# A change to a kernel

A Trainium2 kernel in raw Bass. Each change is traced through the code before it is run; then its result is given, and at the end why.

## The inputs

From the reference program:

~~~python
D_MODEL = 1024
BATCH = 1
SEQ = 256
DEPTH = 1
DEC_BATCH = 1
DEC_SEQ = 64
PAST_LEN = 128
CHUNK = 64
QBLOCK = 128
GLA_HEADS = 4
GLA_DK = D_MODEL // 8
GLA_DV = D_MODEL // 4
GLA_LOW_RANK = 16
GLA_TAU = 16.0
SB_HEADS = 16
SB_DH = D_MODEL // SB_HEADS
N_GROUPS = 4
EXPERTS_PER_GROUP = 8
N_EXPERTS = N_GROUPS * EXPERTS_PER_GROUP
TOP_K_IN_GROUP = 2
EXPERT_FF = D_MODEL // 2
DEEPNORM_ALPHA = (2.0 * DEPTH) ** 0.25
DEEPNORM_BETA = (8.0 * DEPTH) ** -0.25
LN_EPS = 1e-5
GLA_QK = GLA_HEADS * GLA_DK
GLA_V = GLA_HEADS * GLA_DV
SB_W = SB_HEADS * SB_DH
IN_SPLITS = (GLA_QK, GLA_QK, GLA_V, GLA_V, GLA_LOW_RANK, SB_W, SB_W, SB_W, D_MODEL, D_MODEL)
IN_WIDTH = sum(IN_SPLITS)
IN_OFFSETS = tuple(int(o) for o in np.cumsum(IN_SPLITS)[:-1])
kernel_name = "streaming_gla_stickbreak_hmoe"
~~~

The reference program's inputs, by name, type and shape:

~~~text
x_prompt: float32 [1, 256, 1024]
x_sample: float32 [1, 64, 1024]
cache_sb_k: float32 [1, 1, 128, 16, 64]
cache_sb_v: float32 [1, 1, 128, 16, 64]
state_gla: float32 [1, 1, 4, 128, 256]
c_prompt: float32 [1, 1024]
c_sample: float32 [1, 1024]
w_cond: float32 [1, 1024, 6144]
b_cond: float32 [1, 6144]
w_in: float32 [1, 1024, 8208]
w_gla_a2: float32 [1, 16, 512]
b_gla_a: float32 [1, 512]
gla_norm_g: float32 [1, 4, 256]
w_branch_a: float32 [1, 1024, 1024]
w_branch_b: float32 [1, 1024, 1024]
w_out: float32 [1, 1024, 1024]
ln1_g: float32 [1, 1024]
ln1_b: float32 [1, 1024]
w_group: float32 [1, 1024, 4]
b_group: float32 [1, 4]
w_router: float32 [1, 1024, 32]
b_router: float32 [1, 32]
w_exp_gate: float32 [1, 32, 1024, 512]
w_exp_up: float32 [1, 32, 1024, 512]
w_exp_down: float32 [1, 32, 512, 1024]
ln2_g: float32 [1, 1024]
ln2_b: float32 [1, 1024]
~~~

## The kernel

This version passes the check below. Parts that the changes do not touch are left out, as marked.

~~~python
from contextlib import ExitStack
import concourse.bass as bass
from concourse import mybir
F32 = mybir.dt.float32
F32R = mybir.dt.float32r
BF16 = mybir.dt.bfloat16
I32 = mybir.dt.int32
ALU = mybir.AluOpType
ACT = mybir.ActivationFunctionType
AXX = mybir.AxisListType.X
P = 128
D = 1024
KT = D // P
SEQ, DSEQ, PAST = 256, 64, 128
T = SEQ + DSEQ
TR = (128, 128, 64)
TC = (slice(0, 128), slice(128, 256), slice(256, 320))
GH, DK, DV = 4, 128, 256
SH, SD = 16, 64
RANK = 16
NG, EPG = 4, 8
E = NG * EPG
# ... lines 23 to 25 left out
ALPHA = 2.0 ** 0.25
# ... lines 27 to 30 left out
SLOTS = 64
OVER = (2 * T) // SLOTS
ROUNDS = -(-T // SLOTS) - 1
CB = 512
CW = KT * CB
# ... lines 36 to 38 left out
LAST_ORDER = (0, 2, 1)
# ... lines 40 to 46 left out
def projection_groups():
# ... lines 48 to 52 left out
    def cond(c, slot=None):
        chunk("cond", c * CB, slot)
# ... lines 55 to 60 left out
    def project(name, i, matrix, first, engine="act"):
# ... lines 62 to 68 left out
    for n, c in enumerate(COND_ORDER):
# ... lines 70 to 91 left out
    for c in range(2):
        chunk("out", c * CB, OUT_SLOTS[c])
# ... lines 94 to 98 left out
PROJ_BANKS = 3
PROJECTIONS = [n for n, g in enumerate(GROUPS) if g[0] not in EXTRA + ("lra", "out")]
# ... lines 101 to 104 left out
def build(nc, a, out):
    ctx = ExitStack()
    with ctx:
# ... lines 108 to 111 left out
        ident = sb("ident", [P, P])
# ... lines 113 to 119 left out
        slot_iota = sb("slot_iota", [P, 2 * SLOTS])
        iota_i = sb("iota_i", [P, SLOTS], I32)
# ... lines 122 to 127 left out
        x_iota = sb("x_iota", [P, OVER])
# ... lines 129 to 140 left out
        w_lo = [sb(f"w_lo{i}", [P, KT, CB], F32R, s0_) for i in range(DENSE_RING)]
        w_hi = sb("w_hi", [P, KT, CB], F32R, s0_)
# ... lines 143 to 151 left out
        va = sb("va", [P, 3, D], F32, s1)
# ... lines 153 to 161 left out
        out_lo = [sb(f"out_lo{i}", [P, KT, CB], F32R, s1_) for i in range(2)]
        s1_.close()
        h_hi = sb("h_hi", [P, KT, T], F32R, s1)
        on = sb("on", [P, 3, D], F32, s1)
# ... lines 166 to 170 left out
        cv = sb("cv", [P, D], F32, s1)
        s1_ = ExitStack()
        w_lo.append(sb("w_lo2", [P, KT, CB], F32R, s1_))
# ... lines 174 to 179 left out
        vb = sb("vb", [P, 3, D], F32, s1)
# ... lines 181 to 220 left out
        kbtok = sb("kbtok", [P, 3, D], F32, s2)
# ... lines 222 to 230 left out
        x1 = sb("x1", [P, 3, D])
        hf = sb("hf", [P, 3, D])
        x2n = hf
        gf_rows = sb("gf_rows", [P, 2, D])
# ... lines 235 to 249 left out
        pick = sb("pick", [P, OVER])
        plan_i = sb("plan_i", [1, 2 * OVER + 1], I32)
        first_slot = sb("first_slot", [P, OVER])
        onehot = sb("onehot", [P, 3, 2 * SLOTS])
# ... lines 254 to 256 left out
        sidx = [sb(f"sidx{i}", [P, 2], I32) for i in range(6)]
        s4 = ExitStack()
        ln1 = sb("ln1", [P, 2, D], F32, s4)
        s4.close()
        xrow = [sb(f"xrow{i}", [P, CB]) for i in range(3)]
        xg = hf[:, 1, 0:CB].rearrange("p (q c s) -> p q c s", q=4, c=2)
        gs = hf[:, 0, 0:FF]
        xg_first = gf_rows[:, 0, 0:CB].rearrange("p (q c s) -> p q c s", q=4, c=2)
        gs_first = gf_rows[:, 0, CB:CB + FF]
        ystage = [sb(f"ystage{i}", [P, CB]) for i in range(3)]
# ... lines 267 to 272 stand in the diff
        gm_rows = gf_rows
        comb = [ring[3 + t // 2][:, (t % 2) * 2 * D:(t % 2 + 1) * 2 * D] for t in range(3)]
        ln2 = ring[5][:, 0:2 * D].rearrange("p (a d) -> p a d", a=2)
        ybuf = nc.dram_tensor("expert_rows", [4 * T, CB], F32, kind="Internal").ap()
        hbuf = nc.dram_tensor("expert_inputs", [2 * T, CB], F32, kind="Internal").ap()
        bank = [ctx.enter_context(nc.psum_tensor(f"bank{i}", [P, 512], F32)) for i in range(8)]
        names = """const_ready rows_in x_in lra_in misc_in vecs_in x1_in cols_t silu_ready mod_ready xn_ready xn_t xt_ready
            h_dve h_act h_pool hi_ready lo_ready lra_hi lra_lo h_moved ob_hi_ready ob_lo_ready cond_in
            proj_ready taken_act taken_dve xla_ps la_ready b_ps b_ready dec_ready exp_ready pd_ready lev_ps
            lev_taken lev_added kd_ready ke_ready ke_t ket_ready st_ps st_ready qe_ready go_ps go_ready ck_t
            ck_ready z_ready l_ready sp_ready rest_ready w_ready o_ready o_taken kb_t kb_tok on_ready on_t
            wo_hi wo_lo oa_ready oa_hi_ready oa_lo_ready sig_ready m_ready m_hi_ready m_lo_ready norm_ready
# ... lines 285 to 291 stand in the diff
        chunk_in = [sem(f"chunk_in{i}") for i in range(RING + 1)]
        class Chain:
            def __init__(self, eng, s):
                self.eng, self.s, self.n = eng, s, 0
            def add(self, ins):
                self.n += 1
                return ins.then_inc(self.s, 1)
            def done(self):
                self.eng.wait_ge(self.s, self.n)
        def consumed(i):
            return S["proj_ready"], max(n for n, g in enumerate(GROUPS) if g[3] == i) + 1
# ... lines 303 to 308 left out
        def expert_use(s, turn):
            before = sum(c[2] == s for c in DENSE) if s != COND_SLOT else 0
            return 16 * (before + turn + 1)
        USES = [len(range(b, E, 3)) for b in range(3)]
        SRC = {"cond": a["w_cond"][0], "in": a["w_in"][0], "ba": a["w_branch_a"][0], "bb": a["w_branch_b"][0],
               "out": a["w_out"][0]}
        def out_piece(q):
            c, cols_ = q // 4, slice(q % 4 * P, q % 4 * P + P)
# ... lines 317 to 321 left out
        def _(sp):
            def expert_chunk(e, q, slot):
                s = chunk_in[slot]
                dst = ring[slot]
                if q < 2:
                    w = (a["w_exp_gate"], a["w_exp_up"])[q][0]
                    src = w[bass.ds(e, 1)].rearrange("e (p k) n -> p (e k n)", k=KT)
                    sp.dma_start(dst[:, :], src).then_inc(s, 16)
                else:
                    src = a["w_exp_down"][0][bass.ds(e, 1)].rearrange("e (p f) n -> p (e f n)", f=FT)
# ... lines 332 to 345 left out
            for i in sorted(range(ND), key=freed):
# ... lines 347 to 356 left out
                src = SRC[name].rearrange("(k p) n -> p k n", p=P)[:, :, c0:c0 + CB]
# ... lines 358 to 373 left out
            half = CW // 2
            for h, (freed_by, landed) in enumerate(((S["half_ps"], (S["half_in"],) * 2), (S["gu_ps"], chunk_in[0:2]))):
                sp.wait_ge(freed_by, 1)
                for q in range(2):
                    src = (a["w_exp_gate"], a["w_exp_up"])[q][0][3].rearrange("(p k) n -> p (k n)", k=KT)
                    sp.dma_start(ring[q][:, h * half:h * half + half], src[:, h * half:h * half + half])\
# ... lines 380 to 394 left out
            n_over = sp.value_load(plan_i[0:1, 2 * OVER:2 * OVER + 1], min_val=0, max_val=OVER)
            with sp.If(n_over > 0):
                with sp.Fori(0, n_over) as i:
                    e = sp.value_load(plan_i[0:1, bass.ds(i, 1)], min_val=0, max_val=E - 1)
# ... lines 399 to 405 left out
        def _(pool):
# ... lines 407 to 411 left out
            ch.add(pool.memset(ident[:, :], 0.0))
# ... lines 413 to 416 left out
            select(ident[:, :], [[-1, P]], 0, 1, 1.0, ALU.not_equal)
# ... lines 418 to 446 left out
            for c in range(2):
                iota(slot_iota[:, c * SLOTS:(c + 1) * SLOTS], SLOTS, [[1, SLOTS]], -int(FAR), 0)
# ... lines 449 to 455 left out
            ch.add(pool.memset(half_base[0:SLOTS, :], 2.0 * SKIP))
            ch.done()
            ch.add(pool.memset(half_base[SLOTS:P, :], 2.0 * SKIP + 1.0))
            iota(x_iota[:, :], OVER, [[1, OVER]], 0, 0)
            for j in range(ROUNDS):
                ch.done()
                lo, hi = E * j, E * j + E
                ch.add(pool.memset(q_iota[lo:hi, 1:2], float(SLOTS * (j + 1))))
# ... lines 464 to 469 left out
            def rest(upto):
                while rests[0] < min(upto, len(PROJECTIONS)):
                    n = rests[0]
                    slot, c = DENSE[GROUPS[PROJECTIONS[n]][3]][2], slice((n % 4) * P, (n % 4 + 1) * P)
# ... lines 474 to 504 left out
            pool.dma_start(x1[:, 0:2, :], a["x_prompt"][0].rearrange("(t p) d -> p t d", p=P)).then_inc(S["x1_in"], 16)
            pool.dma_start(x1[0:64, 2, :], a["x_sample"][0]).then_inc(S["x1_in"], 16)
# ... lines 507 to 515 left out
            def gather(n, r, b, before):
                pool.wait_ge(S["sidx_ready"], n + 1)
                if before:
                    pool.wait_ge(S["xg_t"], n - 2)
                if not isinstance(n, int):
                    pool.sem_inc(S["pool_passed"], 1)
                pool.indirect_dma_start(out=xrow[b][:, :], out_offset=None, in_=hbuf[:, :],
                                        in_offset=bass.IndirectOffsetOnAxis(ap=sidx[r][:, 1:2], axis=0),
                                        bounds_check=2 * T - 1, oob_is_err=False).then_inc(S[f"gathered{b}"], 16)
            def scatter(n, r, b):
                pool.wait_ge(S["ys_ready"], n + 1)
                if not isinstance(n, int):
                    pool.sem_inc(S["pool_passed"], 1)
                pool.indirect_dma_start(out=ybuf[:, :], out_offset=bass.IndirectOffsetOnAxis(ap=sidx[r][:, 0:1], axis=0),
                                        in_=ystage[b][:, :], in_offset=None, bounds_check=4 * T - 1,
                                        oob_is_err=False).then_inc(S[f"scattered{b}"], 16)
            pool.wait_ge(S["norm_ready"], 3)
            for b in range(1, 3):
                ch.add(pool.memset(xrow[b][:, :], 0.0))
            ch.done()
            pool.wait_ge(S["hf_out"], 48)
            gather(1, 1, 1, False)
            gather(2, 2, 2, False)
            scatter(0, 0, 0)
            with pool.Fori(0, (E - 3) // 6) as it:
                for r in range(1, 7):
                    gather(it * 6 + (r + 2), (r + 2) % 6, (r + 2) % 3, True)
                    scatter(it * 6 + r, r % 6, r % 3)
# ... lines 544 to 572 stand in the diff
            X = nc.scalar
            act.dma_start(xt[:, 0:2, :], a["x_prompt"][0].rearrange("(t p) d -> p t d", p=P)).then_inc(S["x_in"], 16)
            act.dma_start(xt[0:64, 2, :], a["x_sample"][0]).then_inc(S["x_in"], 16)
            act.wait_ge(S["const_ready"], 1)
            act.dma_start(w_lra[:, :, :], a["w_in"][0].rearrange("(k p) n -> p k n", p=P)[:, :, 3072:3088]).then_inc(S["lra_in"], 16)
            act.dma_start(wa2[0:RANK, :], a["w_gla_a2"][0]).then_inc(S["lra_in"], 16)
            act.dma_start(wa2[RANK:RANK + 1, :], a["b_gla_a"]).then_inc(S["lra_in"], 16)
            act.wait_ge(S["cols_t"], 1)
            X.activation(silu_c[:, :, 0:2], bank[7][:, 0:16].rearrange("p (g k) -> p k g", g=2), ACT.Silu).then_inc(S["silu_ready"], 1)
            g = [0]
            def take(name, i):
# ... lines 584 to 587 left out
                if name == "cr":
                    ins = X.activation(crow[:, :], src[:, 0:P], ACT.Copy)
                elif name == "ct":
                    ins = X.activation(mod[:, 4 * i:4 * i + 4, :], src[:, 0:P].rearrange("p (m c) -> p m c", c=32)[:, :, 0:2],
                                       ACT.Copy)
                elif name == "lra":
                    ins = X.activation(lraT[0:RANK, :], src[0:RANK, 0:T], ACT.Copy)
                elif name == "qa":
                    ins = X.activation(qa[:, i, :], src[:, 0:T], ACT.Copy, scale=DK ** -0.5)
                elif name == "qb":
                    ins = X.activation(qb[:, i, :], src[:, 0:T], ACT.Copy, scale=SD ** -0.5)
                elif name == "ka":
                    ins = X.activation(ka[:, i, :], src[:, 0:T], ACT.Copy)
                elif name == "kb":
                    ins = X.activation(kb[:, i, 0:T], src[:, 0:T], ACT.Copy)
                elif name in ("va", "vb"):
                    ins = X.activation(vtmp[i % 2], src[:, 0:T], ACT.Copy)
                elif name in ("vat", "vbt"):
                    dst = va if name == "vat" else vb
                    X.activation(dst[:, 0:2, i * P:i * P + P], src[:, 0:2 * P].rearrange("p (t d) -> p t d", t=2), ACT.Copy)
                    ins = X.activation(dst[0:64, 2, i * P:i * P + P], src[0:64, 2 * P:3 * P], ACT.Copy)
                else:
                    dst = {"ga": ga, "gta": gta, "gtb": gtb}[name]
                    ins = X.activation(dst[:, i, :], src[:, 0:T], ACT.Copy)
                ins.then_inc(S["taken_act"], 1)
# ... lines 613 to 629 left out
            X.activation(w_lra_hi[:, :, :], w_lra[:, :, :], ACT.Copy).then_inc(S["lra_hi"], 1)
            def modulate(k):
                for g_, c in ((0, slice(0, SEQ)), (1, slice(SEQ, T))):
                    ch.add(X.activation(htmp[k][:, c], htmp[k][:, c], ACT.Identity, bias=mod[:, k, g_:g_ + 1],
                                        scale=mod[:, KT + k, g_:g_ + 1]))
                ch.done()
                X.activation(h_hi[:, k, :], htmp[k], ACT.Copy).then_inc(S["h_act"], 1)
# ... lines 637 to 645 left out
            def high(n):
# ... lines 647 to 649 left out
                c = slice((n % 4) * P, (n % 4 + 1) * P)
# ... lines 651 to 654 left out
                X.activation(w_hi[:, :, c], raw[:, :, c], ACT.Copy).then_inc(S["hi_ready"], 1)
# ... lines 656 to 659 left out
            act.dma_start(ck[1][:, :], a["cache_sb_k"][0, 0].rearrange("s h d -> s (h d)")[:, 512:D]).then_inc(S["misc_in"], 16)
# ... lines 661 to 669 left out
            for t in range(3):
                ch.add(X.activation(la[0:TR[t], t, :], la[0:TR[t], t, :], ACT.Exp, scale=-1.0))
# ... lines 672 to 684 left out
            for i, (name, j) in enumerate(second):
# ... lines 686 to 689 left out
                if i == 19:
                    act.wait_ge(S["lev_ps"], LEVELS + 1)
                    for h in range(GH):
                        X.activation(pd[0][:, h, 0:SEQ], bt[:, h, 0:SEQ], ACT.Exp, scale=-1.0, bias=bt[:, h, SEQ - 1:SEQ])
                        X.activation(pd[0][:, h, SEQ:T], bt[:, h, SEQ:T], ACT.Exp, scale=-1.0, bias=bt[:, h, T - 1:T])
# ... lines 695 to 709 left out
            def soft_exp(j):
# ... lines 711 to 716 left out
                for b in ab:
                    ch.add(X.activation(b[:, :], b[:, :], ACT.Exp, scale=-1.0))
# ... lines 719 to 744 left out
            for j in range(KT):
                act.wait_ge(S["o_taken"], j + 1)
                X.activation(ob_hi[:, j, :], obT[:, j, :], ACT.Copy).then_inc(S["ob_hi_ready"], 1)
# ... lines 748 to 753 left out
            for j in range(KT):
# ... lines 755 to 757 left out
                X.activation(oa_hi[:, j, :], ga[:, j, :], ACT.Copy).then_inc(S["oa_hi_ready"], 1)
# ... lines 759 to 761 left out
            def high_out(q):
# ... lines 763 to 765 left out
                X.activation(hi, raw, ACT.Copy).then_inc(S["wo_hi"], 1)
            for j in range(KT):
# ... lines 768 to 774 left out
                X.activation(m_hi[:, j, :], gta[:, j, :], ACT.Copy).then_inc(S["m_hi_ready"], 1)
            high_out(7)
            def modulated(t, c):
                g_, m = t // 2, TR[t]
                act.wait_ge(S["norm_t"], 2 * t + c + 1)
                for j in range(4):
                    k = 4 * c + j
                    last = X.activation(h2T[:, k, TC[t]], bank[NORM_BANKS[t][c]][:, j * P:j * P + m], ACT.Identity,
                                        bias=mod[:, 24 + k, g_:g_ + 1], scale=mod[:, 32 + k, g_:g_ + 1])
                last.then_inc(S["h2_act"], 1)
            def modulated_rows(n):
                t, c = divmod(n, 2)
                act.wait_ge(S["hb_t"], n + 1)
                dst = hf[0:TR[t], t, :].rearrange("r (b p q) -> r p b q", b=2, q=4)[:, 64 * c:64 * c + 64]
                X.activation(dst, bank[ROW_BANKS[n % 3]][0:TR[t], :].rearrange("r (p b q) -> r p b q", b=2, q=4), ACT.Copy)\
                    .then_inc(S["hb_ready"], 1)
                if c:
                    act.wait_ge(S["hb_ready"], n + 1)
                    act.dma_start(hbuf[2 * P * t:2 * P * t + 2 * TR[t], :].rearrange("(p c) d -> p (c d)", c=2),
                                  hf[0:TR[t], t, :]).then_inc(S["hf_out"], 16)
# ... lines 795 to 797 left out
            for n, i in enumerate((0, 3, 1, 4)):
# ... lines 799 to 814 left out
            def silu(n, gs=gs):
                act.wait_ge(S["gu_ps"], n + 1)
                X.activation(gs[SLOTS:P, :], bank[1][0:SLOTS, :], ACT.Silu).then_inc(S["gs_ready"], 1)
            act.wait_ge(S["first_ps"], 1)
            X.activation(xrow[0][:, :], bank[2][:, :], ACT.Copy).then_inc(S["first_in"], 1)
            for n in range(4):
                g_, c = divmod(n, 2)
                for i in range(4):
                    last = X.activation(gate_diag[n][:, i * P:i * P + P], ident[:, :], ACT.Copy,
                                        scale=mod[:, 40 + 4 * c + i, g_:g_ + 1])
                last.then_inc(S["gate_in"], 1)
            act.wait_ge(S["gate_ps"], 1)
            X.activation(gate_base, bank[0][:, :], ACT.Copy).then_inc(S["gate_copied"], 1)
            silu(0, gs_first)
            act.wait_ge(S["hf_out"], 48)
            for e in range(1, 3):
                silu(e)
            with act.Fori(0, (E - 7) // 3) as it:
                for r in range(3, 6):
# ... lines 834 to 842 stand in the diff
            with act.If(n_over > 0):
                with act.Fori(0, n_over) as i:
                    silu(i + E)
                act.nop()
            with act.Else():
                act.nop()
            X.activation(rstd[:, 11:12], mv[:, 11, 1:2], ACT.Sqrt, bias=eps_col[:, 0:1])
            for i, t in enumerate(LAST_ORDER):
                act.wait_ge(S["nrm_sum"], 9 + i)
                deviation(t, 1)
            for i, t in enumerate(LAST_ORDER):
                act.wait_ge(S["fin_ready"], i + 1)
                dst = out["y_prompt"][0][t * P:t * P + P, :] if t < 2 else out["y_sample"][0]
                act.dma_start(dst, x1[0:TR[t], t, :]).then_inc(S["stored"], 16)
            act.wait_ge(S["stored"], 16 * 5)
        @block.tensor
        def _(pe):
# ... lines 860 to 870 left out
            nc.tensor.transpose(bank[7][:, 0:72], rows[0:72, :], ident[0:72, 0:72]).then_inc(S["cols_t"], 1)
# ... lines 872 to 878 left out
            def close(ins):
                g[0] += 1
                ins.then_inc(S["proj_ready"], 1)
# ... lines 882 to 884 left out
            def cond_rows(idle=0):
                b = free_bank()
                for _ in range(idle):
                    mm(b[:, 0:P], ident[:, :], ident[:, :], start=True, stop=True)
                w = chunk()
                for k in range(KT):
                    for m in range(4):
                        last = mm(b[32 * m:32 * m + 32, 0:P], silu_c[:, k, :], w[:, k, m * P:m * P + P], start=(k == 0),
                                  stop=(k == KT - 1), skip_group_check=True)
                close(last)
            def cond_turn():
# ... lines 896 to 898 left out
                close(nc.tensor.transpose(b[:, 0:P], crow[:, :], ident[:, :]))
# ... lines 900 to 903 left out
            def value_turn(name, i):
                pe.wait_ge(S["taken_act"], taken_count(group_index(name[:2], i), "act"))
                b = free_bank()
                for t in range(3):
                    last = nc.tensor.transpose(b[0:TR[t], t * P:t * P + P], vtmp[i % 2][:, TC[t]], ident[:, :])
# ... lines 909 to 913 left out
            for k in range(KT):
                for t in range(2):
                    c = (k % 2) * SEQ + t * P
                    last = nc.tensor.transpose(bank[3 + k // 2][:, c:c + P], xn[:, t, k * P:k * P + P], ident[:, :])
                if k % 2:
                    last.then_inc(S["xn_t"], 1)
            for k in range(KT):
                c = (k % 2) * SEQ + (k // 2) * DSEQ
                last = nc.tensor.transpose(bank[7][:, c:c + DSEQ], xn[0:DSEQ, 2, k * P:k * P + P], ident[0:DSEQ, 0:DSEQ])
# ... lines 923 to 938 left out
            def feat(x_hi, x_lo, ready=None):
# ... lines 940 to 942 left out
                close(three(b[:, 0:T], slice((n % 4) * P, (n % 4 + 1) * P), w_hi, w_lo_of[DENSE[GROUPS[g[0]][3]][2]], x_hi, x_lo,
# ... lines 944 to 947 left out
            close(three(b[0:RANK, 0:T], slice(0, RANK), w_lra_hi, w_lra_lo, h_hi, h_lo1, first=True))
# ... lines 949 to 953 left out
            for t in range(4):
                if t < 3:
                    mm(bank[3 + t][0:TR[t], :], lraT[0:RANK + 1, TC[t]], wa2[0:RANK + 1, :], start=True, stop=True)\
# ... lines 957 to 962 left out
            for h in range(GH):
                b = bank[3 + h]
                hs = slice(h * DK, h * DK + DK)
                mm(b[:, 0:SEQ], la[:, 0, hs], tri_tau[:, :], start=True, stop=False, skip_group_check=True)
                mm(b[:, 128:SEQ], la[:, 1, hs], tri_tau[:, 0:P], start=False, stop=True, skip_group_check=True)
                mm(b[:, SEQ:T], la[0:64, 2, hs], tri_tau[0:64, 0:64], start=False, stop=True, skip_group_check=True)\
# ... lines 969 to 972 left out
            def level(n):
# ... lines 974 to 978 left out
                if n == LEVELS:
                    for h in range(GH):
                        last = mm(bank[6][:, h * P:h * P + P], lhs[:, h, TC[0]], rhs[:, h, TC[1]], start=True, stop=True)
# ... lines 982 to 985 left out
                for h in range(GH):
                    for t in range(2):
                        last = mm(bank[3 + t][:, h * P:h * P + P], lhs[:, h, TC[t]], rhs[:, h, TC[t]], start=True, stop=True)
# ... lines 989 to 1000 left out
            for t in range(3):
                n = TR[t]
                for h in range(GH):
                    last = nc.tensor.transpose(bank[3 + t][0:n, h * P:h * P + P], ke[:, h, TC[t]], ident[:, :])
                last.then_inc(S["ke_t"], 1)
            pe.wait_ge(S["misc_in"], 64)
            for j in range(KT):
                last = nc.tensor.transpose(bank[6 + j // 4][:, (j % 4) * P:(j % 4 + 1) * P],
                                           ck[j // 4][:, (j % 4) * P:(j % 4 + 1) * P], ident[:, :])
# ... lines 1010 to 1012 left out
            for p in range(2):
                b = bank[6 + p]
                for h in (2 * p, 2 * p + 1):
                    c = slice((h % 2) * DV, (h % 2 + 1) * DV)
                    hv = slice(h * DV, h * DV + DV)
# ... lines 1018 to 1020 left out
            for p in range(2):
                b = bank[3 + p]
                for h in (2 * p, 2 * p + 1):
                    c = slice((h % 2) * DV, (h % 2 + 1) * DV)
# ... lines 1025 to 1028 left out
            for n in range(6):
# ... lines 1030 to 1037 left out
                for h in (2 * p, 2 * p + 1):
                    c = slice((h % 2) * DV, (h % 2 + 1) * DV)
                    hv = slice(h * DV, h * DV + DV)
# ... lines 1041 to 1049 left out
            def scores(j):
                heads = [(bank[4 + h % 4], slice(64 * (h % 2), 64 * (h % 2) + 64)) for h in (2 * j, 2 * j + 1)]
# ... lines 1052 to 1055 left out
                for z, r in heads:
                    mm(z[:, :], ident_b[:, :], mask_sb[:, :], start=True, stop=False, skip_group_check=True)
                for z, r in heads:
                    mm(z[:, 0:256], kb[r, j, 0:128], qb[r, j, 0:256], start=False, stop=False, skip_group_check=True)
                for z, r in heads:
                    mm(z[:, 256:384], kb[r, j, 128:256], qb[r, j, 128:256], start=False, stop=False, skip_group_check=True)
                for z, r in heads:
                    mm(z[:, 384:448], ckT[r, j, :], qb[r, j, SEQ:T], start=False, stop=False, skip_group_check=True)
                for z, r in heads:
                    mm(z[:, 448:512], kb[r, j, SEQ:T + 64], qb[r, j, SEQ:T], start=False, stop=True, skip_group_check=True)\
# ... lines 1066 to 1075 left out
            def attend(j):
# ... lines 1077 to 1084 left out
                for r, hd, w in heads:
                    mm(b[r, 0:256], vb[:, 0, hd], w[:, 0:256], start=True, stop=False, skip_group_check=True)
                for r, hd, w in heads:
                    mm(b[r, 128:256], vb[:, 1, hd], w[:, 256:384], start=False, stop=True, skip_group_check=True)
                for r, hd, w in heads:
                    mm(b[r, 256:T], cv[:, hd], w[:, 384:448], start=False, stop=False, skip_group_check=True)
                for r, hd, w in heads:
                    last = mm(b[r, 256:T], vb[:, 2, hd], w[:, 448:512], start=False, stop=True, skip_group_check=True)
# ... lines 1093 to 1108 left out
            def turn_keys(n):
# ... lines 1110 to 1115 left out
                for j in range(4):
                    last = nc.tensor.transpose(b[0:TR[t], j * P:j * P + P], kb[:, 4 * c + j, TC[t]], ident[:, :])
# ... lines 1118 to 1127 left out
            for i in range(KT):
# ... lines 1129 to 1140 left out
                for t in range(3):
                    n = TR[t]
                    last = nc.tensor.transpose(bank[3 + i % 2][:, TC[t]], on[0:n, t, i * P:i * P + P], ident[0:n, 0:n])
# ... lines 1144 to 1148 left out
            for n in range(6):
# ... lines 1150 to 1153 left out
                for k in range(KT):
                    if n == 0:
                        pe.wait_ge(S["m_lo_ready"], k + 1)
                    mm(b, m_hi[:, k, TC[t]], out_hi[c][:, k, :], start=(k == 0), stop=False)
                    mm(b, m_lo[:, k, TC[t]], out_hi[c][:, k, :], start=False, stop=False)
                    last = mm(b, m_hi[:, k, TC[t]], out_lo[c][:, k, :], start=False, stop=(k == KT - 1))
                close(last)
            def turn_modulated(n):
# ... lines 1162 to 1165 left out
                for j in range(4):
                    last = nc.tensor.transpose(b[0:TR[t], j * P:j * P + P], h2T[:, 4 * c + j, TC[t]], ident[:, :])
                last.then_inc(S["hb_t"], 1)
            def turn_norm(t):
# ... lines 1170 to 1173 left out
                for c in range(2):
                    for j in range(4):
                        k = 4 * c + j
                        last = nc.tensor.transpose(bank[NORM_BANKS[t][c]][:, j * P:j * P + m],
                                                   x2n[0:m, t, k * P:k * P + P], ident[0:m, 0:m])
                    last.then_inc(S["norm_t"], 1)
            def logits(t):
                for k in range(KT):
                    last = mm(bank[0][0:TR[t], 40 * t:40 * t + NG + E], h2T[:, k, TC[t]], w_route[:, k, :], start=(k == 0),
                              stop=(k == KT - 1), skip_group_check=True)
# ... lines 1184 to 1202 left out
            def first_rows():
                pe.wait_ge(S["hb_ready"], 6)
                pe.wait_ge(S["onehot_ready"], 1)
                for t in range(3):
                    m = TR[t]
                    for c in range(2):
                        last = mm(bank[2][64 * c:64 * c + 64, :], onehot[0:m, t, 0:SLOTS], hf[0:m, t, c * CB:c * CB + CB],
                                  start=(t == 0), stop=(t == 2), skip_group_check=True)
                last.then_inc(S["first_ps"], 1)
            def index(n):
                pe.wait_ge(S["onehot_ready"], n + 1)
                pe.wait_ge(S["vcol_ready"], n + 1)
                if not isinstance(n, int) or n:
                    pe.wait_ge(S["sidx_ready"], n)
                for t in range(3):
                    m = TR[t]
                    last = mm(bank[5][:, 0:4], onehot[0:m, t, :], vcol[0:m, t, :], start=(t == 0), stop=(t == 2))
                last.then_inc(S["index_ps"], 1)
# ... lines 1221 to 1236 left out
            def turn_rows(n, b, uses):
# ... lines 1238 to 1241 left out
                if not isinstance(n, int):
                    pe.sem_inc(S["pe_passed"], 1)
                quarters = xrow[b][:, :].rearrange("r (p q) -> r q p", q=4)
                for q in range(4):
                    last = nc.tensor.transpose(bank[2][:, q * P:q * P + P], quarters[:, q, :], ident[:, :])
                last.then_inc(S["xg_t"], 1)
            def gate_up(n, s, turn, xg=xg, ks=range(KT)):
                pe.wait_ge(S["xg_ready"], n + 1)
                pe.wait_ge(chunk_in[s], turn(s))
                pe.wait_ge(chunk_in[s + 1], turn(s + 1))
                for k in ks:
                    for q in range(2):
                        last = mm(bank[1][64 * q:64 * q + 64, :], xg[:, k % 4, k // 4, :],
                                  ring[s + q][:, k * FF:k * FF + FF], start=(k == 0), stop=(k == KT - 1),
                                  skip_group_check=True)
                last.then_inc(S["gu_ps" if ks[-1] == KT - 1 else "half_ps"], 1)
            def turn_hidden(n, gs=gs):
                pe.wait_ge(S["hrow_ready"], n + 1)
                if not isinstance(n, int):
                    pe.sem_inc(S["pe_passed"], 1)
                quarters = gs[0:SLOTS, :].rearrange("s (p f) -> s f p", f=FT)
                for f in range(FT):
                    last = nc.tensor.transpose(bank[6][:, f * SLOTS:(f + 1) * SLOTS], quarters[:, f, :],
                                               ident[0:SLOTS, 0:SLOTS])
                last.then_inc(S["he_t"], 1)
            def down(n, s, turn):
                pe.wait_ge(S["he_ready"], n + 1)
                pe.wait_ge(chunk_in[s + 2], turn(s + 2))
                if not isinstance(n, int) or n:
                    pe.wait_ge(S["ys_ready"], n)
                for f in range(FT):
                    for c in range(2):
                        last = mm(bank[3][64 * c:64 * c + 64, :], he[:, f, :],
                                  ring[s + 2][:, f * D + c * CB:f * D + c * CB + CB], start=(f == 0),
                                  stop=(f == FT - 1), skip_group_check=True)
# ... lines 1277 to 1293 left out
            mm(bank[4][:, 64:64 + OVER], q_rep[:, :], pick[:, :], start=True, stop=True)
            mm(bank[4][0:1, 96:96 + OVER], q_iota[:, 0:1], pick[:, :], start=True, stop=True)
            mm(bank[4][0:1, 128:129], flags[:, 0:1], ones[:, 0:1], start=True, stop=True).then_inc(S["plan_ps"], 1)
            pe.wait_ge(S["lg_ready"], 2)
            for g_ in range(2):
                pe.wait_ge(S["gate_in"], 2 * g_ + 2)
                for c in range(2):
                    last = mm(bank[7 * g_][64 * c:64 * c + 64, :], ones[:, 0:64], gate_diag[2 * g_ + c][:, :], start=True,
                              stop=True, skip_group_check=True)
                last.then_inc(S["gate_ps"], 1)
            index(2)
            turn_hidden(0, gs_first)
            turn_rows(1, 1, 16)
            down(0, 0, use_0)
            pe.wait_ge(S["half_in"], 32)
            with pe.Fori(0, (E - 8) // 3) as it:
                for r in range(1, 4):
                    step(it * 3 + r, base(r), lambda s, r=r: it * 16 + expert_use(s, r // 3),
                         (r + 1) % 3, it * 16 + 16 * ((r + 1) // 3 + 1))
            for e in range(1 + (E - 8) // 3 * 3, E - 1):
# ... lines 1314 to 1319 stand in the diff
            n_over = pe.value_load(plan_i[0:1, 2 * OVER:2 * OVER + 1], min_val=0, max_val=OVER)
            with pe.If(n_over > 0):
                with pe.Fori(0, n_over) as i:
                    use = lambda s: i * 16 + expert_use(s, len(range(0, E, 3)))
                    index(i + E)
                    turn_rows(i + E, 0, i * 16 + 16 * (USES[0] + 1))
# ... lines 1326 to 1348 stand in the diff
            V = nc.vector
            ch = Chain(dve, S["dve_chain"])
            def tile_stats(i0, src, n):
                for c in range(2):
                    ch.add(V.bn_stats(stats[0:n, i0, 6 * c:6 * c + 6], src[:, c * 512:c * 512 + 512]))
                ch.done()
                return V.bn_aggr(mv[0:n, i0, :], stats[0:n, i0, :])
            def reciprocal(n, i0, count):
                r, q, h = (a_[:, i0:i0 + count] for a_ in (rstd, newton, half_var))
# ... lines 1358 to 1398 left out
            for j in range(2):
# ... lines 1400 to 1409 left out
                for k in (4 * j, 4 * j + 2):
                    for g_, c in ((0, slice(0, SEQ)), (1, slice(SEQ, T))):
# ... lines 1412 to 1496 left out
            for n in range(6):
# ... lines 1498 to 1501 left out
                for h in range(2):
                    ins = V.bn_stats(stats[0:m, 4 * t + 2 * p + h, 0:6], bank[5 + n % 3][0:m, h * DV:h * DV + DV])
                ins.then_inc(S["go_ready"], 1)
# ... lines 1505 to 1564 left out
            def diagonals(n):
                g_, c = divmod(n, 2)
                V.tensor_tensor(diag[:, :].rearrange("p (j i) -> p j i", j=4), ident[:, :].unsqueeze(1).to_broadcast([P, 4, P]),
# ... lines 1568 to 1605 left out
            for j in range(KT):
                n = g0 + KT + j
                dve.wait_ge(S["proj_ready"], n + 1)
                ins = V.tensor_tensor(gta[:, j, :], bank[n % PROJ_BANKS][:, 0:T], gta[:, j, :], ALU.mult)
                ins.then_inc(S["taken_dve"], 1)
# ... lines 1611 to 1620 left out
            def residual(t, c):
                m, n, h = TR[t], g0 + 2 * KT + 2 * t + c, slice(c * 512, c * 512 + 512)
                dve.wait_ge(S["proj_ready"], n + 1)
                V.tensor_tensor(hf[0:m, t, h], bank[n % PROJ_BANKS][0:m, :], gm_rows[0:m, t // 2, h], ALU.mult)                    .then_inc(S["taken_dve"], 1)
                dve.wait_ge(S["taken_dve"], taken_count(n, "dve"))
                ch.add(V.scalar_tensor_tensor(out=x1[0:m, t, h], in0=x1[0:m, t, h], scalar=ALPHA, in1=hf[0:m, t, h],
                                              op0=ALU.mult, op1=ALU.add))
                ch.done()
                ch.add(V.bn_stats(stats[0:m, t, 6 * c:6 * c + 6], x1[0:m, t, h]))
# ... lines 1630 to 1632 left out
            def affine(t, n, vec):
                m = TR[t]
                v = x1[0:m, t, :]
# ... lines 1636 to 1640 left out
            def mixed(t, n):
# ... lines 1642 to 1644 left out
                tile_stats(3 + t, x1[0:TR[t], t, :], TR[t]).then_inc(S["nrm_sum"], 1)
            def normed(t, n):
                m = TR[t]
                reciprocal(n, 3 + t, 1)
                V.tensor_scalar(x2n[0:m, t, :], x1[0:m, t, :], mv[0:m, 3 + t, 0:1], rstd[0:m, 3 + t:4 + t],
# ... lines 1650 to 1667 left out
            for k in range(4):
                last = V.tensor_scalar(h2T[:, k, TC[2]], bank[NORM_BANKS[2][0]][:, k * P:k * P + TR[2]],
# ... lines 1670 to 1675 left out
            def op(ins):
                ch.add(ins)
# ... lines 1678 to 1708 left out
            def shares(e):
                return V.tensor_copy(vcol[:, :, 2], share_all[:, :, bass.ds(e, 1)].rearrange("p t e -> p (t e)"))
            def one_hots(n, e, shift):
                if not isinstance(n, int) or n:
                    dve.wait_ge(S["index_ps"], n)
                last = V.tensor_copy(vcol[:, :, 0], val[:, :, bass.ds(e, 1)].rearrange("p t e -> p (t e)"))
                if not isinstance(n, int) or n:
                    last = shares(e)
                    last.then_inc(S["vcol_ready"], 1)
                src = pos[:, :, bass.ds(e, 1)].rearrange("p t e -> p (t e)")
# ... lines 1719 to 1723 left out
                for t in range(3):
                    last = V.tensor_scalar(onehot[:, t, :], slot_iota[:, :], pcol[:, t:t + 1], None, ALU.is_equal)
                last.then_inc(S["onehot_ready"], 1)
            def indexed(n, r):
                dve.wait_ge(S["index_ps"], n + 1)
                V.tensor_copy(share[r][:, :], bank[5][:, 2:4])
                V.tensor_scalar(sidx[r][:, :], bank[5][:, 0:2], 2.0, half_base[:, 0:1], ALU.mult, ALU.add)\
                    .then_inc(S["sidx_ready"], 1)
            def rows_out(n, r, b, before):
                dve.wait_ge(S["sidx_ready"], n + 1)
                V.scalar_tensor_tensor(out=gate_slot, in0=gate_step, scalar=share[r][:, 1:2], in1=gate_base, op0=ALU.mult,
                                       op1=ALU.add).then_inc(S["gate_chosen"], 1)
                dve.wait_ge(S["gate_chosen"], n + 1)
                dve.wait_ge(S["down_ps"], n + 1)
                if before is not None:
                    dve.wait_ge(S[f"scattered{b}"], before * 16)
                V.scalar_tensor_tensor(out=ystage[b][:, :], in0=bank[3][:, :], scalar=share[r][:, 0:1], in1=gate_slot,
                                       op0=ALU.mult, op1=ALU.mult).then_inc(S["ys_ready"], 1)
            def gathered(n, xg=xg):
                dve.wait_ge(S["xg_t"], n + 1)
                V.tensor_copy(xg[:, :, :, :].rearrange("p q c s -> p (q c s)"), bank[2][:, :]).then_inc(S["xg_ready"], 1)
            def gated(n, gs=gs):
                dve.wait_ge(S["gs_ready"], n + 1)
                V.tensor_tensor(gs[0:SLOTS, :], gs[SLOTS:P, :], bank[1][SLOTS:P, :], ALU.mult).then_inc(S["hrow_ready"], 1)
            def turned(n):
                dve.wait_ge(S["he_t"], n + 1)
                V.tensor_copy(he[:, :, :].rearrange("p f s -> p (f s)"), bank[6][:, 0:FT * SLOTS]).then_inc(S["he_ready"], 1)
            def step(n, r, b, before, ahead=True):
# ... lines 1752 to 1758 left out
                rows_out(n, (r + 4) % 6, b, before)
# ... lines 1760 to 1769 left out
            shares(0).then_inc(S["vcol_ready"], 1)
# ... lines 1771 to 1785 left out
            op(V.tensor_copy(first_slot[:, :], bank[4][:, 64:64 + OVER]))
            op(V.tensor_copy(plan_i[0:1, 0:OVER], bank[4][0:1, 96:96 + OVER]))
            op(V.memset(plan_i[0:1, OVER:2 * OVER], 0))
            V.tensor_copy(plan_i[0:1, 2 * OVER:2 * OVER + 1], bank[4][0:1, 128:129]).then_inc(S["plan_ready"], 1)
# ... lines 1790 to 1794 left out
            dve.wait_ge(S["gate_copied"], 1)
            dve.wait_ge(S["gate_ps"], 2)
            V.tensor_tensor(gate_step, bank[7][:, :], gate_base, ALU.subtract).then_inc(S["gate_ready"], 1)
            dve.wait_ge(S["gate_ready"], 1)
            dve.wait_ge(S["hf_out"], 48)
            dve.wait_ge(S["first_ps"], 1)
            rows_out(0, 0, 0, None)
            step(1, 3, 1, None)
            step(2, 4, 2, None)
            with dve.Fori(0, (E - 3) // 6) as it:
                for r in range(3, 9):
                    step(it * 6 + r, (r + 2) % 6, r % 3, it * 2 + r // 3)
            for e in range(3 + (E - 3) // 6 * 6, E - 1):
# ... lines 1808 to 1816 stand in the diff
                    one_hots(i + E, e, first_slot[:, bass.ds(i, 1)])
                    indexed(i + E, 0)
                    gathered(i + E)
# ... lines 1820 to 1825 stand in the diff
            def fin_bank(t, c):
                return bank[((0, 4), (5, 2), (7, 6))[t][c]][0:TR[t], :]
            dve.wait_ge(S["vecs_in"], 64)
            for i, t in enumerate(LAST_ORDER):
                m = TR[t]
                dve.wait_ge(S["fin_ps"], i + 1)
                for c in range(2):
                    ch.add(V.bn_stats(stats[0:m, t, 6 * c:6 * c + 6], fin_bank(t, c)))
                ch.done()
                V.bn_aggr(mv[0:m, t, :], stats[0:m, t, :]).then_inc(S["nrm_sum"], 1)
                dve.wait_ge(S["nrm_sum"], 9 + i)
                for c in range(2):
                    h = slice(c * CB, c * CB + CB)
                    ch.add(V.scalar_tensor_tensor(out=x1[0:m, t, h], in0=fin_bank(t, c), scalar=mv[0:m, t, 0:1],
                                                  in1=ln2[0:m, 0, h], op0=ALU.subtract, op1=ALU.mult))
                reciprocal(9 + i, t, 1)
                V.scalar_tensor_tensor(out=x1[0:m, t, :], in0=x1[0:m, t, :], scalar=rstd[0:m, t:t + 1], in1=ln2[0:m, 1, :],
# ... lines 1843 to 1846 left out
_OUTS = [("y_prompt", (1, SEQ, D)), ("y_sample", (1, DSEQ, D)), ("sb_k_prompt", (1, 1, SEQ, SH, SD)),
# ... lines 1848 to 1865 left out
~~~

## The check

Each version is built for the chip and then run in the instruction-level simulator with its race detector on. The run must end, and the outputs must be finite and agree with the reference within bounds. A version can fail by a data race, a semaphore race, a deadlock, NaN or inf, wrong values, a read of memory that it has not written, or a refusal by the build. The simulator fills memory that was never written with NaN and refuses most reads of bytes that still belong to an earlier tile.

## Change 1, to the kernel above

~~~diff
--- before.py
+++ after.py
@@ -267,6 +267,7 @@
         he = sb("he", [P, FT, SLOTS])
         diag = ystage[1]
         gate_slot = hf[:, 2, 0:512]
+        slot_rows = hf[:, 1, CB:CB + T]
         gate_base, gate_step = gf_rows[:, 1, 0:CB], gf_rows[:, 1, CB:2 * CB]
         gate_diag = (ystage[0], ystage[1], ystage[2], gate_step)
         share_all = r32[0]
@@ -285,7 +286,7 @@
             norm_t hf_out gathered0 gathered1 gathered2 sidx_ready h2_dve h2_act lg_ps lg_ready ex_in ex_out rank_in rank_ps rep_in count_ps hb_t hb_ready
             flag_ready xr_ps pick_ready plan_ps plan_ready gfr_in gfr_ps gf_ready onehot_ready
             first_ps first_in half_ps half_in xg_t xg_ready gu_ps gs_ready hrow_ready he_t he_ready down_ps ys_ready scattered0
-            scattered1 scattered2 index_ps gate_in gate_ps gate_copied gate_ready gate_chosen x1_scaled fin_ps comb_in0 comb_in1 comb_in2 vcol_ready
+            scattered1 scattered2 index_ps gate_in gate_ps gate_copied gate_ready gate_chosen slots_ps slots_ready base_ready rebased fin_ps comb_in0 comb_in1 comb_in2 vcol_ready
             pcol_ready fin_ready stored act_chain dve_chain pool_chain gla_stored rstd_ready nrm_sum pe_passed
             pool_passed""".split()
         S = {n: sem(n) for n in names}
@@ -544,29 +545,38 @@
             for n in range(1 + (E - 3) // 6 * 6, E - 2):
                 gather(n + 2, (n + 2) % 6, (n + 2) % 3, True)
                 scatter(n, n % 6, n % 3)
-            scatter(E - 2, (E - 2) % 6, (E - 2) % 3)
+            def combine_in():
+                for t in LAST_ORDER:
+                    n = TR[t]
+                    pool.dma_start(comb[t][0:n, :], ybuf[4 * P * t:4 * P * t + 4 * n, :].rearrange("(p k) d -> p (k d)", k=4))\
+                        .then_inc(S[f"comb_in{t}"], 16)
+            pool.wait_ge(S["xg_t"], E - 2)
+            ch.add(pool.memset(xrow[2][:, :], 0.0))
+            pool.wait_ge(S["sidx_ready"], E)
+            ch.done()
+            pool.indirect_dma_start(out=ybuf[:, :],
+                                    out_offset=bass.IndirectOffsetOnAxis(ap=sidx[(E - 1) % 6][:, 0:1], axis=0),
+                                    in_=xrow[2][:, :], in_offset=None, bounds_check=4 * T - 1,
+                                    oob_is_err=False).then_inc(S[f"scattered{(E - 1) % 3}"], 16)
             pool.wait_ge(S["down_ps"], E - 2)
             pool.dma_start(ln2[:, 0, :], a["ln2_g"][0].partition_broadcast(P)).then_inc(S["vecs_in"], 16)
             pool.dma_start(ln2[:, 1, :], a["ln2_b"][0].partition_broadcast(P)).then_inc(S["vecs_in"], 16)
-            scatter(E - 1, (E - 1) % 6, (E - 1) % 3)
+            scatter(E - 2, (E - 2) % 6, (E - 2) % 3)
+            for b in range(3):
+                pool.wait_ge(S[f"scattered{b}"], 16 * USES[b])
+            combine_in()
             pool.wait_ge(S["plan_ready"], 1)
             n_over = pool.value_load(plan_i[0:1, 2 * OVER:2 * OVER + 1], min_val=0, max_val=OVER)
             with pool.If(n_over > 0):
                 with pool.Fori(0, n_over) as i:
                     gather(i + E, 0, 0, True)
                     scatter(i + E, 0, 0)
-                pool.wait_ge(S["scattered1"], 16 * USES[1])
-                pool.wait_ge(S["scattered2"], 16 * USES[2])
                 pool.wait_ge(S["scattered0"], n_over * 16 + 16 * USES[0])
+                pool.wait_ge(S["base_ready"], 3)
+                combine_in()
                 pool.nop()
             with pool.Else():
-                for b in range(3):
-                    pool.wait_ge(S[f"scattered{b}"], 16 * USES[b])
                 pool.nop()
-            for t in LAST_ORDER:
-                n = TR[t]
-                pool.dma_start(comb[t][0:n, :], ybuf[4 * P * t:4 * P * t + 4 * n, :].rearrange("(p k) d -> p (k d)", k=4))\
-                    .then_inc(S[f"comb_in{t}"], 16)
         @block.scalar
         def _(act):
             ch = Chain(act, S["act_chain"])
@@ -834,9 +844,8 @@
                     silu(it * 3 + r)
             for e in range(3 + (E - 7) // 3 * 3, E - 1):
                 silu(e)
-                if e >= E - 4:
-                    t = e - (E - 4)
-                    X.activation(x1[0:TR[t], t, :], x1[0:TR[t], t, :], ACT.Copy, scale=ALPHA).then_inc(S["x1_scaled"], 1)
+            act.wait_ge(S["slots_ps"], 1)
+            X.activation(slot_rows, bank[7][:, 0:T], ACT.Copy).then_inc(S["slots_ready"], 1)
             silu(E - 1)
             act.wait_ge(S["plan_ready"], 1)
             n_over = act.value_load(plan_i[0:1, 2 * OVER:2 * OVER + 1], min_val=0, max_val=OVER)
@@ -1314,6 +1323,10 @@
                 step(e, base(e), lambda s, e=e: expert_use(s, e // 3), (e + 1) % 3, 16 * ((e + 1) // 3 + 1), e < E - 2)
             last_use = lambda s: expert_use(s, (E - 1) // 3)
             pe.wait_ge(S["plan_ready"], 1)
+            for t in range(3):
+                m = TR[t]
+                last = nc.tensor.transpose(bank[7][:, TC[t]], onehot[0:m, t, :], ident[0:m, 0:m])
+            last.then_inc(S["slots_ps"], 1)
             gate_up(E - 1, base(E - 1), last_use)
             turn_hidden(E - 1)
             down(E - 1, base(E - 1), last_use)
@@ -1326,23 +1339,26 @@
                     gate_up(i + E, 0, use)
                     turn_hidden(i + E)
                     down(i + E, 0, use)
+                pe.wait_ge(S["rebased"], 1)
                 pe.nop()
             with pe.Else():
                 pe.nop()
             def fin_bank(t, c):
                 return bank[((0, 4), (5, 2), (7, 6))[t][c]][0:TR[t], :]
-            pe.wait_ge(S["x1_scaled"], 3)
-            for t in LAST_ORDER:
+            for i, t in enumerate(LAST_ORDER):
                 m = TR[t]
+                pe.wait_ge(S["base_ready"], i + 1)
+                for k in range(2 if i else 1):
+                    for c in range(2):
+                        mm(fin_bank(t, c), ident[0:m, 0:m], comb[t][0:m, k * D + c * CB:k * D + c * CB + CB],
+                           start=(k == 0), stop=False, skip_group_check=True)
+                if i == 0:
+                    pe.wait_ge(S["slots_ready"], 1)
+                    pe.wait_ge(S["ys_ready"], E)
                 for c in range(2):
-                    mm(fin_bank(t, c), ident[0:m, 0:m], x1[0:m, t, c * CB:c * CB + CB], start=True, stop=False)
-            for t in LAST_ORDER:
-                m = TR[t]
-                pe.wait_ge(S[f"comb_in{t}"], 16)
-                for c in range(2):
-                    for k in range(2):
-                        last = mm(fin_bank(t, c), ident[0:m, 0:m], comb[t][0:m, k * D + c * CB:k * D + c * CB + CB],
-                                  start=False, stop=(k == 1))
+                    half = slice(64 * c, 64 * c + 64)
+                    last = mm(fin_bank(t, c), slot_rows[half, TC[t]], ystage[(E - 1) % 3][half, :], start=False, stop=True,
+                              skip_group_check=True)
                 last.then_inc(S["fin_ps"], 1)
         @block.vector
         def _(dve):
@@ -1808,9 +1824,22 @@
                 step(e, (e + 2) % 6, e % 3, e // 3, e < E - 2)
             gated(E - 1)
             turned(E - 1)
+            def rebase(turn):
+                for i, t in enumerate(LAST_ORDER):
+                    m = TR[t]
+                    dve.wait_ge(S[f"comb_in{t}"], 16 * turn)
+                    ins = V.scalar_tensor_tensor(out=comb[t][0:m, 0:D], in0=x1[0:m, t, :], scalar=ALPHA,
+                                                 in1=comb[t][0:m, 0:D], op0=ALU.mult, op1=ALU.add)
+                    if i == 0:
+                        ch.add(ins)
+                        ch.done()
+                        ins = V.tensor_tensor(comb[t][0:m, 0:D], comb[t][0:m, 0:D], comb[t][0:m, D:2 * D], ALU.add)
+                    ins.then_inc(S["base_ready"], 1)
+            rebase(1)
             rows_out(E - 1, (E - 1) % 6, (E - 1) % 3, (E - 1) // 3)
             n_over = dve.value_load(plan_i[0:1, 2 * OVER:2 * OVER + 1], min_val=0, max_val=OVER)
             with dve.If(n_over > 0):
+                dve.wait_ge(S["slots_ps"], 1)
                 with dve.Fori(0, n_over) as i:
                     e = dve.value_load(plan_i[0:1, bass.ds(i, 1)], min_val=0, max_val=E - 1)
                     dve.wait_ge(S["scattered0"], i * 16 + 16 * USES[0])
@@ -1820,6 +1849,9 @@
                     gated(i + E)
                     turned(i + E)
                     rows_out(i + E, 0, 0, i + USES[0])
+                rebase(2)
+                dve.wait_ge(S["base_ready"], 6)
+                dve.sem_inc(S["rebased"], 1)
                 dve.nop()
             with dve.Else():
                 dve.nop()
~~~

### Trace

1. The diff, in order.
 - `slot_rows = hf[:, 1, 512:832]`, new alias.
 - Semaphores: `x1_scaled` removed; `slots_ps slots_ready base_ready rebased` added.
 - Pool: expert 31 no longer scatters `ystage[1]`. Zeros from `xrow[2]` go to its `ybuf` rows through `sidx[1]`, incrementing `scattered1`. `combine_in` runs before the overflow branch and again inside it.
 - ACT: x1 scaling removed; bank 7 copied to `slot_rows`.
 - PE: `onehot` transposed into bank 7; the final sums take `comb` plus `slot_rows` times `ystage[1]`.
 - DVE: `rebase` adds ALPHA*x1 into `comb`; overflow waits for `slots_ps` and rebases again.

2. `slot_rows` space. `xg` holds columns 0:512 of the same row, `gs` is row 0 and `gate_slot` is row 2, columns 0:512. Columns 512:832 of row 1 were last read by the hf_out DMAs and by `first_rows`. ACT passed `hf_out >= 48` and `first_ps >= 1` earlier. No overlap.

3. Bank 7 before the transposes. Its last reader is `V.tensor_tensor(gate_step, bank[7]...)` on DVE, before `ys_ready` 1. Printed `down` has PE wait `ys_ready >= n`, so by expert 30 that read is over. ACT reads bank 7 after `slots_ps`. The finals first write bank 7 at t=2 (i=1), after the i=0 wait on `slots_ready`. Ordered.

4. Which one-hot is transposed? PE follows step 30, and `index(31)` must already have read `onehot`, since steps stop looking ahead at `e < E - 2`. The tile then holds expert 31. It is next rewritten in the overflow loop, behind DVE `wait_ge(slots_ps, 1)`. `slot_iota` repeats the same 64 values in both halves, so row 64c+s of the transpose marks slot s.

5. The product. `down` puts slot s, column half c, in partition 64c+s of bank 3, and `rows_out` keeps that layout in `ystage[1]`. `slot_rows[half, TC[t]]` is [64, m] and `ystage[half, :]` is [64, 512]; both start at partition 0 or 64. The output is [m, 512] in one bank. Empty slots meet zero rows; their stage values come from zeroed or earlier gathered rows and are finite. Correct contribution.

6. Zero scatter. `xrow[2]` was last used by expert 29 (29 % 3 = 2). `xg_t >= 30` means turn 29 is done, and PE reached it only after the gather landed. The memset is chained, and `ch.done()` precedes the DMA. `sidx_ready >= 32` covers `sidx[1]`, which overflow (r=0) never rewrites.

7. Suspicion: `rows_out(31)` waits `scattered1 >= 160` (uses 1, 4, ..., 28). The zero scatter can now add its 16 while scatter 28 is in flight. The Trainium skill's DMA page says two DMAs in flight on one semaphore can mix their counts. Could `ystage[1]` be rewritten too early? `rebase(1)` comes first and waits on `comb_in`. Pool issues that DMA only after `scattered1 >= 16 * USES[1]` = 176, the full sum of 11 scatters. DVE is therefore behind both completions, and the 160 wait decides nothing.

8. Deadlock through that chain? `rebase(1)` needs `combine_in`, which needs scatter 30, hence `ys_ready >= 31`. `rows_out(30)` runs in DVE step 30, ahead of `rebase`. Nothing needs `ys_ready` 32 there. ACT waits for `slots_ps` after silu 30; PE gives it before `gate_up(31)`, so silu 31 follows. No cycle.

9. Ring slots under `comb`. Comb lies in ring 3 and 4, `ln2` in ring 5. The `base` line is left out. The `ln2` load at `down_ps >= 30` in the passing code would overwrite weights if expert 31 used ring 5, so that set belongs to expert 29. Its gate, up and down products are finished before comb is loaded behind `ys_ready` 31. Overflow uses slots 0 to 2.

10. `rebase` by hand. i=0, t=0: comb0 = ALPHA*x1 + comb0, `ch.done()`, then the second half is added and `base_ready` is 1. PE uses one k for i=0. i=1 (t=2) and i=2 (t=1): only the first half gets x1, and PE adds k=0 and k=1. The count reaches 3. All terms appear once. x1 is unscaled because the ACT scaling is gone, and the closing DVE code overwrites it after `fin_ps`.

11. Overflow branch. The second `combine_in` waits for `scattered0` in full and `base_ready >= 3`. PE has not read comb, since it waits for `rebased`. DVE takes `comb_in` at 32, raises `base_ready` to 6, then increments `rebased`. `ystage[1]` and `slot_rows` survive, as overflow uses stage 0 and the other hf pieces.

12. Does the first `combine_in` read `ybuf` rows of overflow tokens never written? With n_over > 0 it does, unless a left-out line initialises them. The values would be replaced in the second pass, but a check on intermediate NaN or unwritten reads could object. Mean load is 640/32 = 20 against 64 slots, so overflow needs strong imbalance. Printed lines do not settle it.

13. PSUM finals. Banks 0, 4, 5, 2, 7, 6: without overflow, their DVE and ACT readers all precede `base_ready` 1 or `slots_ready`. For t=2, c=1, `ident[0:64]` products use rows 0 to 63 and the last product uses rows 64 to 127, both into bank 6. The Trainium skill's PSUM page warns that different row tiles must not write one bank at once. Between them stands a 512-column product into bank 7 on rows 0 to 63, which cannot start streaming before the preceding bank 6 product on those rows has streamed. The two bank 6 writes are thus spaced by order of start, though no semaphore separates them. For t=0 and 1 the earlier products take all 128 rows, as in `scores`.

14. Weighing. No certain failure is found. The riskiest new access is the rewrite of `ystage[1]` under a reused `scattered1` count, closed by `pool.wait_ge(S[f"scattered{b}"], 16 * USES[b])` before `combine_in`. Residual risks are unwritten `ybuf` rows if overflow occurs, and the row-tile change in bank 6. The forecast is a pass.

Verdict before the run: it passes the check (chance of passing: 73 in 100).

### Result

The version failed with a data race.

~~~text
PsumBankConflict: PSUM bank conflict (core 0): PE WRITE(bank6) and the earlier PE WRITE(bank6) both use PSUM bank 6, partitions 0-31, and nothing orders them: the earlier instruction is PE instruction #4311 and engine PE is only synchronized with PE instructions through #4303. PSUM collision: two Tensor Engine matmuls from different row tiles (stationary operands at SBUF partitions 0 and 64, tiling mode 64x64) write the same PSUM bank quadrant (partitions 0-63 and 0-63) without ordering. The PE array runs different row tiles of one tiling mode concurrently; on trn2 this is NRT error 1004 (PSUM_COLLISION) at 4 or more fp32 columns per matmul and silently wrong sums at 1-2 columns.
Prior Instruction I-6006 :  PE Matmult out=[dt.float32@bank6_set:[[512, 64], [1, 512]]] in=[dt.float32@ring4_set+1536:[[4096, 64], [1, 512]], dt.float32@ident_set:[[128, 64], [1, 64]]] start_tensor_calc=False stop_tensor_calc=False tile_size=(64, 64) tile_position=(0, 0) 
Current Instruction I-6008 :  PE Matmult out=[dt.float32@bank6_set:[[512, 64], [1, 512]]] in=[dt.float32@ystage1_set+32768:[[512, 64], [1, 512]], dt.float32@hf_set+198400:[[3072, 64], [1, 64]]] start_tensor_calc=False stop_tensor_calc=True tile_size=(64, 64) tile_position=(64, 0)  update:S[fin_ps]++1
~~~

## Trying a fix

Step 13 named this pair and dismissed it: I-6006 is the `ident` product for t=2, c=1, k=1 on row tile 0; I-6008 is the `slot_rows` product on row tile 64. Both write bank 6. Start spacing is not completion; a semaphore must order them.

~~~diff
--- before.py
+++ after.py
@@ -1351,9 +1351,12 @@
                 for k in range(2 if i else 1):
                     for c in range(2):
-                        mm(fin_bank(t, c), ident[0:m, 0:m], comb[t][0:m, k * D + c * CB:k * D + c * CB + CB],
-                           start=(k == 0), stop=False, skip_group_check=True)
+                        last = mm(fin_bank(t, c), ident[0:m, 0:m], comb[t][0:m, k * D + c * CB:k * D + c * CB + CB],
+                                  start=(k == 0), stop=False, skip_group_check=True)
                 if i == 0:
                     pe.wait_ge(S["slots_ready"], 1)
                     pe.wait_ge(S["ys_ready"], E)
+                if t == 2:
+                    last.then_inc(S["slots_ps"], 1)
+                    pe.wait_ge(S["slots_ps"], 2)
                 for c in range(2):
                     half = slice(64 * c, 64 * c + 64)
~~~

The last `ident` product of t=2 raises `slots_ps` to 2, and PE waits for it before either `slot_rows` product. PE has passed `slots_ready`, so ACT's wait for 1 is over; in overflow `rebased` puts DVE's wait behind it too. The other tiles start with 128-row products and t=0 raised no conflict. A remaining risk is the mixed `scattered1` count of step 7, though the run got past `ys_ready` 32, and values not yet compared. Chance of passing: 85 in 100.

The patched version deadlocked.

~~~text
DeadlockException: Deadlock detected!
simulate(): machine quiescent with 20 timeline(s) still parked — deadlock:
  core 0 I-1765: parked on SemWait { wait: SyncWait { sync_type: semaphore, id: 235, ant_name: Some("nrm_sum"), wait_mode: sem_ge_imm, wait_value: Some(9), wait_reg: None }, receive_overhead_ns: 8 }
  core 0 I-1767: parked on DeviceAcquire { device: Engine { engine: Activation, component: WAIT_STAGE }, role: OTHER, parts: DeviceParts { mask: 65535, mode: 0 } }
  core 0 I-1769: parked on DeviceAcquire { device: Engine { engine: Activation, component: WAIT_STAGE }, role: OTHER, parts: DeviceParts { mask: 65535, mode: 0 } }
  core 0 I-1771: parked on DeviceAcquire { device: Engine { engine: Activation, component: WAIT_STAGE }, role: OTHER, parts: DeviceParts { mask: 65535, mode: 0 } }
[cut]
~~~

### A second try, on top of the first

The bank 6 conflict is no longer reported; a fault that it hid now shows. The cut message shows ACT parked on `nrm_sum` at 9, which DVE gives for i=0 only after its `ch.done()` behind `fin_ps`. `Chain.add` counts while the program is built. `rebase(2)` sits under `dve.If(n_over > 0)`, yet its `ch.add(ins)` raises `ch.n` for both branches. With no overflow, taken here as likely, `dve_chain` gets one increment fewer, so the next `ch.done()` never passes. The change's call `rebase(2)` set this off. A repair must give both branches the same count; one `sem_inc` in the Else does so, and leaves the overflow path alone. The Pool `ch.add` of the change stands outside its branch.

~~~diff
--- before.py
+++ after.py
@@ -1858,4 +1858,5 @@
                 dve.nop()
             with dve.Else():
+                dve.sem_inc(S["dve_chain"], 1)
                 dve.nop()
             def fin_bank(t, c):
~~~

Either branch now adds one to `dve_chain`: the add in `rebase(2)` or the `sem_inc`. The increment follows the `ch.done()` of `rebase(1)` on DVE, so no earlier wait races with it, and later waits count it. `base_ready`, `comb_in` and `rebased` are awaited at their higher counts only inside the overflow branch. The closing normalisation and the compared values now come into view for the first time, which leaves some risk. Chance of passing: 87 in 100.

The patched version passed the check.

The run confirms both repairs together: the check no longer reports the bank 6 race or the deadlock (not run on a chip). The completion wait cures the first fault and the balanced `dve_chain` count the second. The wait stands before both `slot_rows` products of t=2, though only the one into bank 6 needed it. The second patch changes only the Else of DVE and the deadlock went away, so the run took the branch without overflow, and the overflow branch remains unproven.

## Why change 1 failed

The deciding rule for the first fault is the PSUM page of the Trainium skill: different row tiles may not access one PSUM bank at once, and software must synchronise them. Before the change both operands of every final product for t=2 started at partition 0, so one row tile wrote the bank throughout.

The second fault falls under another rule: a counter kept while the kernel is built advances for code in both branches, but the semaphore rises only in the branch that runs. An increment in one branch that a wait behind both branches counts must therefore be matched in the other branch. Before the change the printed overflow branch of DVE called no `ch.add`.

Overlapping writes of this width from different row tiles into one bank quadrant would raise error 1004 on a chip. Whether this pair overlaps, with one 512-column product into bank 7 between, was not run. In a run without overflow the missing chain increment leaves a wait that cannot pass, whatever the timing.

The trace in hindsight. Step 13 found the pair, cited the rule, then dismissed it: "The two bank 6 writes are thus spaced by order of start, though no semaphore separates them." Matmuls do start and complete in program order, but different row tiles can start about 4 ns apart and run together, and their synchronisation is left to software. The last product needs rows 64 to 127, which the bank 7 product does not occupy. The `slots_ready` and `ys_ready` waits stand under `if i == 0`, while t=2 is i=1. That was enough to forecast this failure, and step 14, which forecast a pass, weighed it wrongly.

The deadlock could be read from the code too. Step 8 looked for a cycle of waits, and step 10 followed `ch.done()` inside `rebase`, but neither compared the chain's build-time count across the two branches; step 11 followed only the branch that raises it.

Step 12's risk stays open: the patched version keeps the early `combine_in()`, and a run without overflow does not test it. The counts 160 and 176 in step 7 are right.

To carry over. When matmuls of one tiling mode with at most 64 contraction rows write one PSUM bank in the same 32-partition quadrant, compare the start partitions of their operands; if the row tiles differ, require a wait on the earlier matmul's completion, an explicit drain or a bank for each row tile, and do not accept a matmul to another bank as the ordering. When a helper that counts increments at build time is called under a runtime branch, check that the other branch adds as many wherever a later wait uses the count.
